# A change to a kernel

A Trainium2 kernel in raw Bass. Each change is traced through the code before it is run; then its result is given, and at the end why.

## The inputs

From the reference program:

~~~python
D_MODEL = 1024
BATCH = 1
SEQ = 256
DEPTH = 2
D_MIX = D_MODEL
CONV_W = D_MIX // 4
CONV_K = 31
POOL_W = D_MIX // 4
POOL_WINDOWS = (2, 4, 8, 16)
POOL_G = 4
POOL_GW = POOL_W // POOL_G
HEAD_DIM = 64
ATTN_W = D_MIX // 2
N_HEADS = ATTN_W // HEAD_DIM
IDX_HEADS = 4
IDX_DIM = 64
TOPK_MAX = 256
Q_BLOCK = 128
ROPE_THETA = 10000.0
PLE_DIM = 256
EPS = 1e-6
SPLITS = (CONV_W, CONV_W, CONV_W,
          POOL_W, POOL_W,
          ATTN_W, ATTN_W, ATTN_W, ATTN_W,
          IDX_HEADS * IDX_DIM, IDX_DIM, IDX_HEADS)
D_IN = 3 * CONV_W + 2 * POOL_W + 4 * ATTN_W + IDX_HEADS * IDX_DIM + IDX_DIM + IDX_HEADS
CTX_LEN = 256
GRID_W = 64
NEG_INF = -1e30
GLA_HEADS = 6
GLA_DK = 32
GLA_DV = 64
GLA_LOWRANK = 16
GLA_TAU = 16.0
GLA_CHUNK = 16
ROPE_BASE = 10000.0
SC_WIDTH = 256
SC_GROUPS = 4
NA_HEADS = 6
NA_DH = 64
NA_WIN_ROWS = 8
NA_WIN_COLS = 16
FFN_DIM = 2816
GLA_QK = GLA_HEADS * GLA_DK
GLA_V = GLA_HEADS * GLA_DV
NA_W = NA_HEADS * NA_DH
_drawn_inputs = setup_inputs
def setup_inputs(seed=0):
    out = dict(first_inputs(seed))
    for name, value in second_inputs(seed + 1).items():
        if name != "x":
            out[name + "_2"] = value
    return out
def setup_inputs(seed=0):
    import zlib
    import numpy as np
    out = dict(_drawn_inputs(seed))
    spreads = {}
    factors = {'conv_dw_b': 4.73,
     'conv_ln_b': 8.0,
     'conv_pw_b': 5.814,
     'pool_b': 6.271,
     'gla_wg2_fw_2': 2.916,
     'gla_bg_fw_2': 8.0,
     'gla_wg2_bw_2': 2.872,
     'gla_bg_bw_2': 8.0,
     'gla_norm_g_2': 6.386,
     'sc_conv_b_2': 8.0,
     'na_rpb_2': 64.0,
     'ffn_conv_b_2': 7.119,
     'norm_ffn_g_2': 2.962}
    for name, (base, spread) in spreads.items():
        noise = np.random.default_rng([zlib.crc32(name.encode()), seed]).standard_normal(out[name].shape)
        drawn = base * np.exp(spread * noise) if base else spread * noise
        out[name] = __import__('jax').numpy.asarray(drawn.astype(out[name].dtype))
    for name, factor in factors.items():
        out[name] = (out[name] * factor).astype(out[name].dtype)
    return out
~~~

## The kernel

This version passes the check below. Parts that the changes do not touch are left out, as marked.

~~~python
from contextlib import ExitStack
import numpy as np
import concourse.bass as bass
from concourse import mybir
F32 = mybir.dt.float32
F32R = mybir.dt.float32r
ALU = mybir.AluOpType
ACT = mybir.ActivationFunctionType
AX_X = mybir.AxisListType.X
P = 128
T = 256
TC = 512
# ... lines 13 to 15 left out
KS = D // P
DEPTH = 2
# ... lines 18 to 48 left out
FFN = 2816
FT = FFN // P
# ... lines 51 to 60 left out
def param_columns():
    cols, at = {}, 0
    def add(name, n):
        nonlocal at
        cols[name] = at
        at += n
    for l in range(DEPTH):
        for name, n in (("norm", KS), ("bin", NZ1), ("dww", 2 * CONV_K), ("dwb", 2), ("lng", 2), ("lnb", 2),
                        ("pwb", 2), ("poolb", 2), ("pools", 2), ("bv", 4)):
            add(f"{name}{l}", n)
    add("fin1", KS)
    for l in range(DEPTH):
        for name, n in (("nmix", KS), ("nffn", KS), ("bada", 48), ("glag", 1), ("scw", 6), ("scbias", 2),
                        ("fw", 3 * 2 * FT), ("fb", 2 * FT)):
            add(f"{name}{l}", n)
    add("fin2", KS)
    add("cvec", 2 * KS)
    return cols, at
# ... lines 79 to 89 stand in the diff
    widths, native, beside = [], [], []
    def add(ws, unsplit=False):
        widths.extend(ws)
        native.extend([unsplit] * len(ws))
    def rows(units):
        beside.extend([(len(widths) + AHEAD, ROW)] * units)
    def dots(units):
        beside.extend([(len(widths) + AHEAD, DOT)] * units)
    for l in range(DEPTH):
        add([UNIT] * 4)
        for t in range(NZ1):
            add([UNIT], t >= NATIVE_FROM)
# ... lines 102 to 116 stand in the diff
        for m in range(KS):
            add([UNIT, UNIT, 6 * P])
            dots(DOTS_DOWN[m] if l == 0 else 0)
    order = []
    for w in range(len(widths)):
        order.extend([kind for at, kind in beside if at == w] + [w])
    return widths, native, order
WIDTHS, NATIVE, ORDER = stream()
NW, NU = len(WIDTHS), len(ORDER)
W_AT = [ORDER.index(w) for w in range(NW)]
R_AT = [u for u in range(NU) if ORDER[u] == ROW]
D_AT = [u for u in range(NU) if ORDER[u] == DOT]
DOT_N = [2 if t < ROW_TILES + 4 else 1 for t in DOT_TILES for _ in range(4)]
SPLIT_W = [w for w in range(NW) if not NATIVE[w]]
SPLIT_NO = [sum(not x for x in NATIVE[:w]) for w in range(NW)]
# ... lines 132 to 141 left out
def build(nc, ws, prm, crep, cc, c1, c2, xt, ptin, mat1, wgp, nab, out):
    with ExitStack() as ctx:
# ... lines 144 to 158 left out
        MOD = sb(ctx, "MOD", [P, DEPTH, 48, 2])
        GM = sb(ctx, "GM", [P, KS, 2])
# ... lines 161 to 167 left out
        def prm_col(name, i=0, n=1):
            a = PC[name] + i
            return PRM[:, a:a + n]
# ... lines 171 to 236 left out
        SQ2 = sb(st, "SQ2", [P, KS, TC])
# ... lines 238 to 240 left out
        HHI = sb(st, "HHI", [P, FT, TC], F32R)
        HLO = sb(st, "HLO", [P, FT, TC], F32R)
# ... lines 243 to 256 left out
        def bl(ap, n):
            return ap.unsqueeze(2).broadcast_to([ap.shape[0], ap.shape[1], n])
# ... lines 259 to 306 left out
        def items2(uc):
            return [(pr, qt, T if own else TC, own) for pr in range(NAH // 2) for own in ((False, True) if uc else (False,))
                    for qt in range(TT)]
        def ends_pair(it, uc=False):
            return it[1] == TT - 1 and it[3] == uc
        SH1, SC1, G1, SH2, SC2, G2 = (KS * i for i in range(6))
# ... lines 313 to 339 left out
        def _(pool):
# ... lines 341 to 345 left out
            for l in range(DEPTH):
# ... lines 347 to 355 left out
                nc.gpsimd.tensor_tensor(PB[:], prm_col(f"poolb{l}", 0, 2), prm_col(f"pools{l}", 0, 2), ALU.mult).then_inc(S("pb_ready"), 1)
# ... lines 357 to 399 left out
        def _(pe):
# ... lines 401 to 411 left out
            def rows(b, s0=0, s1=KS, at=0, tiles=1):
                if s0 == 0 and at == 0 and b in held:
                    pe.wait_ge(*held[b])
                for s in range(s0, s1):
                    u = R_AT[me.r]
                    if s % 2 == 0:
                        pe.wait_ge(S(f"raw{u % RAW}"), 16 * (u // RAW + 1))
                    g = 32 * (s % 4)
                    ins = nc.tensor.matmul(bank[b][g:g + 32, :], CV2[:, s, 8 - 2 * at:40 - 2 * at],
                                           RAWB[:, u % RAW, (s % 2) * 512:(s % 2 + 1) * 512],
                                           start=(s < 4 and at == 0), stop=(s >= 4 and at == tiles - 1))
                    if s % 2 == 1:
                        ins.then_inc(S("row_done"), 1)
                        me.r += 1
            def columns(b, tiles=1):
                pe.wait_ge(S("rows_copied"), me.nth("rows_copied"))
                for j in range(4):
                    ins = nc.tensor.matmul(bank[b][:, 2 * tiles * j:2 * tiles * (j + 1)], ROWS[:, j * P:(j + 1) * P],
                                           cst("sel")[:, 0:2 * tiles], start=True, stop=True)
                ins.then_inc(S("cols_ready"), 1)
                read_by(b, "mod_done")
# ... lines 433 to 575 left out
            def attention(items, score, p, pt_bank, out, uc=False, between=None):
                n = len(items)
                for i in range(n + 3):
# ... lines 579 to 604 left out
                    if i >= 3:
# ... lines 606 to 614 left out
                        if ends_pair(it, uc):
# ... lines 616 to 645 left out
            for l in range(DEPTH):
# ... lines 647 to 787 left out
                for t in range(NZ1):
# ... lines 789 to 796 left out
                    if t in ROWS1:
                        i = ROWS1.index(t)
                        pe.wait_ge(S("c_ready"), 1)
                        rows(5, 4 * (i % 2), 4 * (i % 2) + 4, i // 2, 2)
                    if t == ROW_GROUP_AT:
                        columns(5, 2)
# ... lines 803 to 831 left out
                ple()
                ple()
                fm_side_by_side(2, T, x_lat, "wo_freed", "y_split", Y_ORDER, 6, conv_mix)
                for m in range(2, KS):
                    fm(KS, T, x_lat, "wo_freed")
                fm_side_by_side(2, T, x_mid, "gate_freed", "h_split")
                for m in range(2, KS):
                    fm(KS, T, x_mid, "gate_freed")
                    if l > 0 and m in (4, 6):
                        weighted_sums(m - 4)
            me.seen["z_freed"] = NZ1 * DEPTH
            me.seen["t_ready"] = KS * (DEPTH + 1)
            for l in range(DEPTH):
                uc = l < DEPTH - 1
                n, rhs = (TC, x_all) if uc else (T, x_lat)
                seqs = 2 if uc else 1
# ... lines 848 to 858 stand in the diff
                        pe.wait_ge(*held[b])
                    ins = nc.tensor.matmul(bank[b][:, 0:T], c2v("perm"), ZB[:, t, 0:T], start=True, stop=True)
                    ins.then_inc(S("rot_ready"), 1)
                    read_by(b, "rot_freed")
                def gates(i):
                    q, d, b = i // 2, i % 2, GATE_BANK[i]
                    if b in held:
                        pe.wait_ge(*held[b])
                    r = slice(32 * d, 32 * d + 17)
                    for t in range(2):
                        ins = nc.tensor.matmul(bank[b][:, t * 192:(t + 1) * 192],
                                               ZB[r, Z2["glr"], (2 * q + t) * P:(2 * q + t + 1) * P], WG[r, :],
                                               start=True, stop=True)
                    ins.then_inc(S("gate_ready"), 1)
                    read_by(b, "g_ready")
                def beside_values(u):
# ... lines 875 to 906 left out
                def turn_keys():
                    pe.wait_ge(S("kx_ready"), me.nth("kx_ready"))
                    for j in range(3):
# ... lines 910 to 912 left out
                        for k in (0, 1, 2, 3) if uc else (0, 2, 3):
# ... lines 914 to 916 left out
                def states():
                    pe.wait_ge(S("kt_copied"), me.nth("kt_copied", 3))
                    for j in range(2):
# ... lines 920 to 922 left out
                        for q in range(seqs):
# ... lines 924 to 937 left out
                    for d in range(2):
                        r = slice(64 * d, 64 * d + 64)
                        for q in range(seqs):
# ... lines 941 to 947 left out
                def gated_tile(i):
                    pe.wait_ge(S("qd_ready"), me.nth("qd_ready"))
                    for j in range(3):
# ... lines 951 to 953 left out
                        for c in range(NCH):
                            ins = nc.tensor.matmul(bank[b][key_rows(j, c), c * P:(c + 1) * P], keys(j, c, 2 * seqs)[:, i, :],
# ... lines 956 to 995 left out
                def output_means():
                    if 4 in held:
                        pe.wait_ge(*held[4])
                    for k in range(3):
                        pe.wait_ge(S("osq_ready"), me.nth("osq_ready"))
                        for i in range(2 * seqs):
# ... lines 1002 to 1005 left out
                def output_scales():
                    pe.wait_ge(S("ors_ready"), me.nth("ors_ready"))
                    for k in range(3):
# ... lines 1009 to 1011 left out
                        for i in range(2 * seqs):
# ... lines 1013 to 1018 left out
                for i, name in enumerate(TILES2):
                    lat = name in LAT_ONLY and not uc
# ... lines 1021 to 1023 left out
                    if l == 0 and i in ROWS2:
                        h = ROWS2.index(i)
                        rows(7, 4 * h, 4 * h + 4)
                    if l == 0 and i == NFIRST - 1:
                        columns(7)
# ... lines 1029 to 1036 left out
                for i in range(2 * seqs):
                    gated_tile(i)
                pe.wait_ge(S("af_ready"), me.nth("af_ready", 2))
                for pr in range(3):
                    ins = gated_latent(pr)
                    if not uc:
                        ins.then_inc(S("gpv_done"), 1)
                        read_by(O_BANK[pr], "og_read")
                if uc:
                    pe.wait_ge(S("af_ready"), me.nth("af_ready", 2))
                    for pr in range(3):
                        ins = gated_context(pr)
                        ins.then_inc(S("gpv_done"), 1)
                        read_by(O_BANK[pr], "og_read")
                def end_of_gated(i):
                    if i == 0:
# ... lines 1053 to 1061 stand in the diff
                    return nc.tensor.matmul(bk[:, 0:nk], ZB[half(e), Z2["nq"] + pr, o + qt * P:o + (qt + 1) * P],
                                            ZB[half(e), Z2["nk"] + pr, o:TC], start=True, stop=True)
                def pv2(j, it, bk):
                    pr, qt, nk, own = it
                    o, k0 = (T, 2) if own else (0, 0)
                    for kt in range(nk // P):
                        for e in range(2):
                            h = 2 * pr + e
                            ins = nc.tensor.matmul(bk[half(e), o + qt * P:o + (qt + 1) * P],
                                                   V2[:, k0 + kt, VW + h * 64:VW + (h + 1) * 64],
                                                   PT2[:, j % 2, e, kt * P:(kt + 1) * P], start=(kt == 0), stop=(kt == nk // P - 1))
                    return ins
                attention(items2(uc), score2, L2, lambda e: (4 + e, 0), pv2, uc, end_of_gated)
                pe.wait_ge(S("y_split"), me.nth("y_split", 5))
# ... lines 1076 to 1089 stand in the diff
                    fm(FT, n, lambda s: (HHI[:, s, 0:n], HLO[:, s, 0:n]), "wo_freed", "hid_split" if m == 0 else None)
                    stats_behind(m, n, SQF)
            spread_scales("r_tok", "r_spread")
        @block.scalar
        def _(act):
            me = Side(act, "act")
            split = 0
            def A(out, in_, func=ACT.Copy, **kw):
                return nc.scalar.activation(out, in_, func, **kw)
            def split_to(n):
                nonlocal split
                while split < min(n, NW):
                    u, k, w = W_AT[split], SPLIT_NO[split], WIDTHS[split]
                    split += 1
                    if NATIVE[split - 1]:
                        continue
# ... lines 1106 to 1121 left out
            def shift_hi(l, n, shift, rests=()):
                for s in range(KS):
# ... lines 1124 to 1126 left out
                    for c in range(n // T):
                        w = slice(c * T, (c + 1) * T)
                        ins = A(NHI[:, s, w], TB2[:, s, w], ACT.Identity, bias=MOD[:, l, shift + s, c:c + 1])
                    ins.then_inc(S("xh_ready"), 1)
            def copy_rows(b, tiles=1):
                me.r += tiles * ROW_U
                act.wait_ge(S("row_done"), me.r)
                if made_rows[0] > 0:
                    act.wait_ge(S("cols_ready"), me.nth("cols_ready"))
                made_rows[0] += 1
                A(ROWS[:], bank[b][:]).then_inc(S("rows_copied"), 1)
# ... lines 1138 to 1144 left out
            def residual(n, units, sq):
                ring = sq.shape[1]
                for m in range(KS + 2):
                    if m < KS:
                        rest(units)
                    if m >= 3 and m % 2 == 1 and m < KS:
                        act.wait_ge(S("wo_freed"), me.nth("wo_freed", 2))
                        if m - 3 >= ring:
                            act.wait_ge(S("sq_used"), 2 * summed[0] + (m - 5) // 2)
                        squares(n, sq, m - 3, min(m - 3, ring - 2))
                    if m >= KS:
                        act.wait_ge(S("wo_freed"), me.nth("wo_freed"))
                        if m == KS and m - 2 >= ring:
                            act.wait_ge(S("sq_used"), 2 * summed[0] + (m - 4) // 2)
                        k = min(KS, ring) - 2 + m - KS
                        A(sq[:, k, 0:n], X[:, m - 2, 0:n], ACT.Square).then_inc(S("sq_ready"), 1)
                summed[0] += 1
                me.tile += KS
            def unscaled_hi(l, s):
                A(NHI[:, s, 0:T], X[:, s, 0:T], ACT.Identity, scale=prm_col(f"norm{l}", s)).then_inc(S("xh_ready"), 1)
# ... lines 1165 to 1168 left out
            def softmax(items, lbuf, ptbuf, stb, scale, done, together, between=None):
                n = len(items)
                for i in range(n + 2):
                    if i < n:
                        k, nk = i % 3, items[i][2]
                        act.wait_ge(S("l_ready"), me.nth("l_ready"))
                        for e in range(2):
                            A(lbuf[:, k, e, 0:nk], lbuf[:, k, e, 0:nk], ACT.Exp, bias=stb[:, k, 1, e:e + 1], scale=scale,
# ... lines 1177 to 1197 left out
            for l in range(DEPTH):
# ... lines 1199 to 1219 left out
                for t in range(TT):
                    made_values(t, TT)
                    A(V1[:, t, :], bank[6 + t][:], ACT.Identity, scale=GR[:, 3, t:t + 1]).then_inc(S("v_freed"), 1)
                if l == 0:
                    act.wait_ge(S("ld_prm"), 16)
                    act.wait_ge(S("cv_zeroed"), 1)
                    A(CV2[:, :, 8:10], prm_col("cvec", 0, 2 * KS).rearrange("p (s c) -> p s c", c=2), ACT.Silu).then_inc(S("c_ready"), 1)
                def attend(k):
# ... lines 1228 to 1235 left out
                    if k < n:
                        s, nk = k % 3, ITEMS1[k][2]
                        act.wait_ge(S("l_ready"), me.nth("l_ready"))
                        for e in range(2):
                            A(L1[:, s, e, 0:nk], L1[:, s, e, 0:nk], ACT.Exp, bias=ST1[:, s, 1, e:e + 1], scale=HD ** -0.5,
# ... lines 1241 to 1243 left out
                        for e in range(2):
                            A(L1[:, s, e, 0:nk], L1[:, s, e, 0:nk], ACT.Identity, scale=ST1[:, s, 3, e:e + 1]).then_inc(S("p_ready"), 1)
                def beside(t):
# ... lines 1247 to 1254 left out
                def out(i):
                    for pr in (2 * i, 2 * i + 1):
                        ins = A(OB[:, pr, :], bank[6 + i][:, pr % 2 * T:(pr % 2 + 1) * T], ACT.Identity, bias=prm_col(f"bv{l}", pr))
# ... lines 1258 to 1264 left out
                for t in range(UNDIVIDED):
                    rest()
                    act.wait_ge(S("zr_ready"), me.nth("zr_ready"))
                    A(Z[:, t, :], Z[:, t, :], ACT.Identity, bias=prm_col(f"bin{l}", t)).then_inc(S("z_freed"), 1)
                    beside(t)
                for t in range(UNDIVIDED, NZ1):
# ... lines 1271 to 1275 left out
                    A(Z[:, t, :], bank[t % 4 if t < ATTEND_FROM - 1 else t % 2][:, 0:T], ACT.Identity,
                      bias=prm_col(f"bin{l}", t)).then_inc(S("z_freed"), 1)
# ... lines 1278 to 1280 left out
                    if t == ROW_GROUP_AT - 1:
                        copy_rows(5, 2)
                    beside(t)
# ... lines 1284 to 1291 left out
                    if INDEX_AT <= t < INDEX_AT + 4:
                        for i in (2 * (t - INDEX_AT), 2 * (t - INDEX_AT) + 1):
# ... lines 1294 to 1297 left out
                            A(RL[:, i % 2, 0:nk], bank[6 + i % 2][:, 0:nk], ACT.Relu, scale=HD ** -0.5).then_inc(S("idx_freed"), 1)
# ... lines 1299 to 1311 left out
                    if t == 22:
                        act.wait_ge(S("pw_ready"), me.nth("pw_ready"))
                        act.wait_ge(S("pb_ready"), l + 1)
                        for m in range(2):
                            ins = A(YP[:, m, :], bank[5][:, m * T:(m + 1) * T], ACT.Identity, bias=PB[:, m:m + 1],
                                    scale=prm_col(f"pools{l}", m))
# ... lines 1318 to 1344 left out
                for k in range(2):
                    ins = A(CV[:, k, :], CV[:, k, :], ACT.Silu, bias=prm_col(f"lnb{l}", k), scale=prm_col(f"lng{l}", k))
                ins.then_inc(S("conv_silu"), 1)
                for m in range(2):
                    act.wait_ge(S("pw_ready"), me.nth("pw_ready"))
                    A(CT[:, m, :], bank[6 + m][:, 0:T], ACT.Identity, bias=prm_col(f"pwb{l}", m)).then_inc(S("pw_freed"), 1)
# ... lines 1351 to 1359 left out
                for m in range(KS + 2):
# ... lines 1361 to 1367 left out
                        squares(T, Y1, m - 3, m - 3)
                    if l == 0 and m >= 2:
                        unscaled_hi(1, m - 2)
                    if l > 0 and m < KS:
                        act.wait_ge(S("tc_ready"), m + 1)
                        A(NHI[:, m, T:TC], TBC[:, m, :], ACT.Identity, bias=MOD[:, 0, SH1 + m, 1:2]).then_inc(S("xh_ready"), 1)
            rest()
            guess(GR[:, 0, :], GR[:, 2, :], "ms_eps")
            act.wait_ge(S("x_split"), me.nth("x_split", KS * DEPTH))
            act.wait_ge(S("y_split"), me.nth("y_split", KS * DEPTH))
            act.wait_ge(S("pw_freed"), 2 * DEPTH)
            me.seen["z_freed"] = NZ1 * DEPTH
            for l in range(DEPTH):
                uc = l < DEPTH - 1
                n = TC if uc else T
# ... lines 1383 to 1389 stand in the diff
                    for b in range(4):
                        t = (b + 2) % 4 if l == 0 and v == 0 else b
                        made_values(b, 4)
                        A(V2[:, t, v * VW:(v + 1) * VW], bank[b][:, 0:VW]).then_inc(S("v_freed"), 1)
                def gate_abs(i):
                    act.wait_ge(S("gate_ready"), me.nth("gate_ready"))
                    A(gate_part(GTA, i), bank[GATE_BANK[i]][:, 0:VW].rearrange("p (t k) -> p t k", t=2),
                      ACT.Abs).then_inc(S("act_chain"), 1)
                def tile(i):
                    unit()
                    name = TILES2[i]
                    w = T if name in LAT_ONLY and not uc else TC
                    z, g = ZB[:, i, 0:w], bank[me.next_tile()][:, 0:w]
                    if name == "glr":
                        ins = A(z, g, ACT.Identity, bias=cst("glrone"))
                    elif name == "gqa":
                        ins = A(z, g, scale=GDK ** -0.5)
                    elif name == "gqk":
                        ins = A(z, g, ACT.Identity, scale=cst("qsc"))
                    elif name == "nq":
                        ins = A(z, g, scale=64 ** -0.5)
# ... lines 1411 to 1419 left out
                def cross_exponentials():
                    act.wait_ge(S("ref_ready"), me.nth("ref_ready"))
                    act.wait_ge(S("pads_set"), l + 1)
                    for j, d, r in SETS:
                        for q in range(seqs):
# ... lines 1425 to 1427 left out
                            A(KX[r, j, q * P:(q + 1) * P], BG[r, j, far:far + P], ACT.Exp, scale=-1.0, bias=MR[r, j, 16 + q:17 + q])
                    for j in range(3):
                        A(KX[:, j, T:TC], BG[:, j, T:TC], ACT.Exp, scale=-1.0, bias=MR[:, j, 18:19])
# ... lines 1431 to 1434 left out
                def key_exponentials(j):
                    act.wait_ge(S("ek_centred"), me.nth("ek_centred"))
                    a, b = ((0, 320), (320, 672), (672, 1184))[j]
                    A(EK[:, a * 2 * seqs:b * 2 * seqs], EK[:, a * 2 * seqs:b * 2 * seqs], ACT.Exp).then_inc(S("ex_ready"), 1)
# ... lines 1439 to 1441 left out
                if l == 0:
                    for s in range(KS):
# ... lines 1444 to 1446 left out
                        A(NHI[:, s, 0:T], TB2[:, s, 0:T], ACT.Identity, bias=MOD[:, l, SH1 + s, 0:1]).then_inc(S("xh_ready"), 1)
# ... lines 1448 to 1453 left out
                for i in range(NFIRST):
                    tile(i)
                    if l == 0 and i == ROWS2[1]:
                        copy_rows(7)
# ... lines 1458 to 1464 left out
                A(GTA, GTA, ACT.Exp, scale=-1.0).then_inc(S("act_chain"), 1)
# ... lines 1466 to 1468 left out
                for i in range(NFIRST, NZ2):
# ... lines 1470 to 1488 left out
                    if i == 14:
                        for j in range(3):
                            act.wait_ge(S("kt_ready"), me.nth("kt_ready"))
                            for a, b in ((0, TC),) if uc else ((0, P), (T, TC)):
# ... lines 1493 to 1498 left out
                def end_of_gated(i):
                    if i == 0:
                        guess(GS[:, 0, 0:12 * seqs], GS[:, 2, 0:12 * seqs], "oms_eps")
                    if i == 1:
                        act.wait_ge(S("sc_ready"), me.nth("sc_ready", 2))
                        for k in range(2):
                            A(NHI[:, 3 + k, 0:n], ZB[:, Z2["scx"] + k, 0:n]).then_inc(S("xh_ready"), 1)
                    if i == 3:
                        for k in range(3):
                            output_hi(k)
                def done2(it):
                    if ends_pair(it, uc):
                        k = it[0]
                        A(OY[:, k, 0:n], bank[6 + k % 2][:, 0:n]).then_inc(S("o_freed"), 1)
                        act.wait_ge(S("o_freed"), me.nth("o_freed"))
                        A(NHI[:, 5 + k, 0:n], OY[:, k, 0:n]).then_inc(S("xh_ready"), 1)
# ... lines 1515 to 1526 stand in the diff
                    if p < FT:
                        for w in range(2):
                            unit()
                            j = w * FT + p
                            if w == 0 and p >= 3:
                                act.wait_ge(S("hid_split"), me.nth("hid_split"))
                            A(CF[:, w, p % 3, 0:n], bank[me.next_tile()][:, 0:n], ACT.Identity,
                              bias=prm_col(f"fb{l}", j), scale=prm_col(f"fw{l}", 2 * FT + j)).then_inc(S("centre_ready"), 1)
                    if 1 <= p < FT + 1:
                        act.wait_ge(S("up_freed"), me.nth("up_freed", 2))
                        A(CF[:, 0, (p - 1) % 3, 0:n], CF[:, 0, (p - 1) % 3, 0:n], ACT.Silu).then_inc(S("fsilu_ready"), 1)
                    if l == 0 and p == 1:
                        act.wait_ge(S("ld_crep"), 16)
                        A(CREP[:], CREP[:], ACT.Silu).then_inc(S("crep_ready"), 1)
                    if p >= 2:
# ... lines 1542 to 1544 left out
                residual(n, 3, SQF)
            guess(GR[:, 0, 0:TT], GR[:, 2, 0:TT], "ms_eps")
        @block.vector
        def _(dve):
# ... lines 1549 to 1601 left out
            def unscaled_lo(l, s):
                dve.wait_ge(S("xh_ready"), me.nth("xh_ready"))
                V.scalar_tensor_tensor(NLO[:, s, 0:T], X[:, s, 0:T], prm_col(f"norm{l}", s), NHI[:, s, 0:T].bitcast(F32),
# ... lines 1605 to 1609 left out
            def modulation(b, tiles=1):
                l, first = taken[0] // ROW_TILES, 4 * (taken[0] % ROW_TILES)
                taken[0] += tiles
                dve.wait_ge(S("cols_ready"), me.nth("cols_ready"))
                for i in range(tiles):
                    at = slice(first + 4 * i, first + 4 * i + 4)
                    made = bank[b][:, 0:8 * tiles].rearrange("p (j r c) -> p j r c", j=4, c=2)[:, :, i, :]
                    ins = V.tensor_tensor(MOD[:, l, at, :], made, bl(prm_col(f"bada{l}", at.start, 4), 2), ALU.add)
                ins.then_inc(S("mod_done"), 1)
            taken = [0]
            def dot():
                k = me.nth("dot") - 1
                u, tile = D_AT[k], DOT_TILES[k // 4]
# ... lines 1623 to 1626 left out
                for c in range(DOT_N[k]):
                    if k > 0 or c > 0:
                        dve.wait_ge(S("dot_summed"), me.nth("dot_summed"))
                    V.tensor_tensor_reduce(out=DP[:], in0=RAWB[:, u % RAW, :], in1=CREP[:, c, :], scale=1.0,
                                                 scalar=prm_col(f"bada{l}", at), op0=ALU.mult, op1=ALU.add,
                                                 accum_out=MOD[:, l, at, c:c + 1]).then_inc(S("dot_summed"), 1)
            def softmax(items, bias, lbuf, stb, scale, together, between=None):
                n = len(items)
                for i in range(n + 1):
                    if i < n:
# ... lines 1637 to 1640 left out
                        for e in range(2):
                            V.tensor_tensor_reduce(out=lbuf[:, k, e, 0:nk], in0=bank[(2 * i + e) % 3][:, 0:nk], in1=bias(items[i], e),
                                                   scale=1.0, scalar=-3.0e38, op0=ALU.add, op1=ALU.max,
                                                   accum_out=stb[:, k, 0, e:e + 1]).then_inc(S("s_freed"), 1)
                        dve.wait_ge(S("s_freed"), me.nth("s_freed", 2))
                        V.tensor_scalar(stb[:, k, 1, :], stb[:, k, 0, :], -scale, None, ALU.mult).then_inc(S("l_ready"), 1)
# ... lines 1647 to 1665 left out
            for l in range(DEPTH):
# ... lines 1667 to 1680 left out
                for s in range(KS + 1):
# ... lines 1682 to 1685 left out
                    if s < KS:
                        V.scalar_tensor_tensor(Y1[:, s, :], X[:, s, 0:T], prm_col(f"norm{l}", s), MS1[:, 3, :],
# ... lines 1688 to 1695 left out
                if l == 0:
                    dve.wait_ge(S("ld_prm"), 16)
                    V.scalar_tensor_tensor(PICK2[:, :, 3], prm_col("fin1", 0, KS), 1.0 / D, prm_col("fin1", 0, KS),
# ... lines 1699 to 1741 left out
                def taps(k0, k1):
                    for k in range(k0, k1):
                        for m in range(2):
                            w, src = prm_col(f"dww{l}", m * CONV_K + k), UP[:, m, k:k + T]
                            if k == 0:
                                ins = V.tensor_scalar(CV[:, m, :], src, w, prm_col(f"dwb{l}", m), ALU.mult, ALU.add)
# ... lines 1748 to 1758 left out
                def attend(k):
                    n = len(ITEMS1)
                    if k < n:
# ... lines 1762 to 1765 left out
                        for e in range(2):
                            V.tensor_tensor_reduce(out=L1[:, s, e, 0:nk], in0=bank[2 + e][:, 0:nk], in1=MB[:, qt, 0:nk],
                                                   scale=1.0, scalar=-3.0e38, op0=ALU.add, op1=ALU.max,
# ... lines 1769 to 1783 left out
                for t in range(NZ1):
# ... lines 1785 to 1792 left out
                    if t == ROW_GROUP_AT + 1:
                        modulation(5, 2)
# ... lines 1795 to 1860 left out
                if l > 0:
                    V.scalar_tensor_tensor(GM[:], MOD[:, 0, SC1:SC1 + KS, :], 1.0, bl(prm_col("nmix0", 0, KS), 2),
                                           ALU.add, ALU.mult).then_inc(S("dve_chain"), 1)
                    dve.wait_ge(S("dve_chain"), me.nth("dve_chain"))
                    V.tensor_tensor(GF[:], GM[:, :, 0], prm_col("fin1", 0, KS), ALU.mult).then_inc(S("gf_made"), 1)
                    dve.wait_ge(S("rc_copied"), 1)
                me.tile += KS
                for m in range(KS):
                    if l > 0:
                        V.scalar_tensor_tensor(TBC[:, m, :], X[:, m, T:TC], GM[:, m, 1:2], RC[:],
# ... lines 1871 to 1882 left out
                for m in range(KS):
# ... lines 1884 to 1892 left out
                    if l > 0:
                        dve.wait_ge(S("xh_ready"), me.nth("xh_ready"))
                        V.scalar_tensor_tensor(NLO[:, m, T:TC], TBC[:, m, :], MOD[:, 0, SH1 + m, 1:2], NHI[:, m, T:TC].bitcast(F32),
# ... lines 1896 to 1909 left out
            me.seen["r_spread"] = DEPTH + 1
            dve.wait_ge(S("r_spread"), DEPTH + 1)
            me.seen["t_ready"] = KS * DEPTH
            for s in range(KS + 1):
                if s == 4:
                    rest()
                if s < KS:
                    V.scalar_tensor_tensor(TB2[:, s, 0:T], X[:, s, 0:T], GF[:, s:s + 1], bank[4][:, 0:T],
                                           ALU.mult, ALU.mult).then_inc(S("t_ready"), 1)
                if s >= 1:
                    dve.wait_ge(S("xh_ready"), me.nth("xh_ready"))
                    dve.wait_ge(S("t_ready"), me.nth("t_ready"))
                    V.scalar_tensor_tensor(NLO[:, s - 1, 0:T], TB2[:, s - 1, 0:T], MOD[:, 0, SH1 + s - 1, 0:1],
                                           NHI[:, s - 1, 0:T].bitcast(F32), ALU.add, ALU.subtract).then_inc(S("x_split"), 1)
            for s in range(KS):
# ... lines 1925 to 1931 stand in the diff
                    if s in rests:
                        rest()
                    for c in range(n // T):
                        w = slice(c * T, (c + 1) * T)
                        if s < KS:
                            ins = V.scalar_tensor_tensor(TB2[:, s, w], X[:, s, w], GM[:, s, c:c + 1], bank[4][:, w], ALU.mult, ALU.mult)
                    if s < KS:
                        ins.then_inc(S("t_ready"), 1)
                    if s >= 1:
                        dve.wait_ge(S("xh_ready"), me.nth("xh_ready"))
                        dve.wait_ge(S("t_ready"), me.nth("t_ready"))
                        for c in range(n // T):
                            w = slice(c * T, (c + 1) * T)
                            ins = V.scalar_tensor_tensor(NLO[:, s - 1, w], TB2[:, s - 1, w], MOD[:, l, shift + s - 1, c:c + 1],
                                                         NHI[:, s - 1, w].bitcast(F32), ALU.add, ALU.subtract)
                        ins.then_inc(S("x_split"), 1)
            def residual(l, n, gate, units, sq, dots=(), beside=None):
                for m in range(KS):
                    rest(units)
                    for _ in range(dots[m] if dots else 0):
                        dot()
                    if m == 2 and beside is not None:
                        beside()
                    add_squares(m, n, sq)
                    dve.wait_ge(S("unit_done"), me.u)
                    b = bank[me.next_tile()]
                    for c in range(n // T):
                        w = slice(c * T, (c + 1) * T)
                        ins = V.scalar_tensor_tensor(X[:, m, w], b[:, w], MOD[:, l, gate + m, c:c + 1], X[:, m, w],
                                                     ALU.mult, ALU.add)
                    ins.then_inc(S("wo_freed"), 1)
            def seq(ap, n):
                return ap.rearrange("p (s t) -> p s t", t=T)
            dve.wait_ge(S("x_new"), me.nth("x_new", KS * (DEPTH + 1)))
            for l in range(DEPTH):
                uc = l < DEPTH - 1
                n = TC if uc else T
                seqs = 2 if uc else 1
                nt = 2 * seqs
                if uc:
                    rest(2)
                else:
# ... lines 1974 to 1980 stand in the diff
                    V.tensor_tensor(AM[:, 0:T], bank[4 + t][:, 0:T], c2v("sin"), ALU.mult).then_inc(S("rot_freed"), 1)
                    V.tensor_tensor(z, z, c2v("cos"), ALU.mult).then_inc(S("dve_chain"), 1)
                    dve.wait_ge(S("rot_freed"), me.nth("rot_freed"))
                    dve.wait_ge(S("dve_chain"), me.nth("dve_chain"))
                    V.tensor_tensor(z, z, AM[:, 0:T], ALU.add).then_inc(S("rope_done"), 1)
                    dve.wait_ge(S("rope_done"), me.nth("rope_done"))
                def short_conv(k):
                    a, x = ZB[:, Z2["scc"] + k, 0:n], ZB[:, Z2["scx"] + k, 0:n]
                    V.tensor_tensor(a, a, x, ALU.mult).then_inc(S("dve_chain"), 1)
                    dve.wait_ge(S("dve_chain"), me.nth("dve_chain"))
                    w = [prm_col(f"scw{l}", 2 * tap + k) for tap in range(3)]
                    V.tensor_scalar(x, a, w[1], prm_col(f"scbias{l}", k), ALU.mult, ALU.add).then_inc(S("dve_chain"), 1)
                    dve.wait_ge(S("dve_chain"), me.nth("dve_chain"))
                    a, y = seq(a, n), seq(x, n)
                    V.scalar_tensor_tensor(y[:, :, 1:], a[:, :, :-1], w[0], y[:, :, 1:], ALU.mult, ALU.add).then_inc(S("dve_chain"), 1)
# ... lines 1996 to 2012 left out
                def centre_keys(j):
                    dve.wait_ge(S("pads_set"), l + 1)
                    for js, d, r in SETS:
                        if js != j:
                            continue
                        for c in range(NCH):
# ... lines 2019 to 2022 left out
                            ins = V.tensor_tensor(o[:, :, k] if j > 0 and o.shape[2] == P else o, bl(m, w),
                                                  BG[r, j, 0:n].rearrange("p (i t) -> p i t", t=P)[:, :, k], ALU.subtract)
                    ins.then_inc(S("ek_centred"), 1)
                def cross_products():
                    dve.wait_ge(S("ex_ready"), me.nth("ex_ready"))
                    dve.wait_ge(S("qk_folded"), l + 1)
                    for j, d, r in SETS:
                        q, k = ZB[r, Z2["gqk" if j == 2 else "gqa"], 0:n], (K45[r, 0:n] if j == 2 else ZB[r, Z2["gka"], 0:n])
                        if j == 2:
                            qx = QX[r, 512:1024].rearrange("p (q t) -> p q t", t=T)[:, 0:seqs, P * (1 - d):P * (2 - d)]
                        else:
                            qx = QX[r, j * T:(j + 1) * T].rearrange("p (q t) -> p q t", t=P)[:, 0:seqs, :]
                        V.tensor_tensor(qx, qx, q.rearrange("p (q t) -> p q t", t=T)[:, :, P * (1 - d):P * (2 - d)], ALU.mult)
                        kx = KX[r, j, 0:T].rearrange("p (q t) -> p q t", t=P)[:, 0:seqs, :]
# ... lines 2037 to 2059 left out
                def keep_own_heads():
                    dve.wait_ge(S("sc_ready"), me.nth("sc_ready", 2))
                    for j in range(2):
                        dve.wait_ge(S("st_ready"), me.nth("st_ready"))
                        V.tensor_tensor(SZ[:, 512 * j:512 * j + T * seqs].rearrange("p (q v) -> p q v", v=T),
                                        bank[4 + j][:, 0:T * seqs].rearrange("p (q v) -> p q v", v=T), bc(c2v("bd4"), seqs),
# ... lines 2066 to 2070 left out
                    kinds = slice(0, 3, 1 if uc else 2)
                    V.tensor_tensor(SZ[:, 1536:1920].rearrange("p (q v) -> p q v", v=P)[:, kinds, :],
                                    bank[6][:, 0:384].rearrange("p (q v) -> p q v", v=P)[:, kinds, :],
                                    bc(c2v("bd2"), 1 + seqs), ALU.mult).then_inc(S("sz_ready"), 1)
# ... lines 2075 to 2093 left out
                def output(k):
                    z = ZB[:, Z2["r"] + k, 0:n]
                    dve.wait_ge(S("osq_ready"), me.nth("osq_ready"))
                    V.scalar_tensor_tensor(z, bank[O_BANK[k]][:, 0:n], prm_col(f"glag{l}"), z,
# ... lines 2098 to 2111 left out
                if l == 0:
                    modulation(7)
# ... lines 2114 to 2167 left out
                            output_lo(k)
                dve.wait_ge(S("nb_zeroed"), l + 1)
                def bias2(it, e):
                    pr, qt, nk, own = it
                    if own:
                        return NB[:, pr % 2, e, qt, T:TC]
                    if qt == 0 and e == 0:
                        loaded = (2, 1)[pr % 2] * l + pr // 2 + 1
                        dve.wait_ge(S(f"ld_nb{pr % 2}"), 32 * loaded)
                    return NB[:, pr % 2, e, qt, :]
                if l == 0:
                    me.seen["s_freed"] = 2 * len(ITEMS1) * DEPTH
                softmax(items2(uc), bias2, L2, ST2, 1.0, False, end_of_gated)
                for k in range(3):
                    dve.wait_ge(S("xh_ready"), me.nth("xh_ready"))
# ... lines 2183 to 2194 stand in the diff
                            rest()
                            if l == 0 and 2 * p + w in DOTS_UP:
                                dot()
                            dve.wait_ge(S("unit_done"), me.u)
                            dve.wait_ge(S("centre_ready"), me.nth("centre_ready"))
                            b = seq(bank[me.next_tile()][:, 0:n], n)
                            y = seq(CF[:, w, p % 3, 0:n], n)
                            j = w * FT + p
                            V.scalar_tensor_tensor(y[:, :, 1:], b[:, :, :-1], prm_col(f"fw{l}", j),
                                                   y[:, :, 1:], ALU.mult, ALU.add).then_inc(S("dve_chain"), 1)
                            dve.wait_ge(S("dve_chain"), me.nth("dve_chain"))
                            V.scalar_tensor_tensor(y[:, :, :-1], b[:, :, 1:], prm_col(f"fw{l}", 4 * FT + j),
                                                   y[:, :, :-1], ALU.mult, ALU.add).then_inc(S("up_freed"), 1)
                    if 1 <= p < FT + 1:
                        k = (p - 1) % 3
                        dve.wait_ge(S("fsilu_ready"), me.nth("fsilu_ready"))
                        V.tensor_tensor(CF[:, 1, k, 0:n], CF[:, 1, k, 0:n], CF[:, 0, k, 0:n], ALU.mult).then_inc(S("hid_ready"), 1)
                    if p >= 2:
                        dve.wait_ge(S("hh_ready"), me.nth("hh_ready"))
                        V.tensor_tensor(HLO[:, p - 2, 0:n], CF[:, 1, (p - 2) % 3, 0:n],
                                        HHI[:, p - 2, 0:n].bitcast(F32), ALU.subtract).then_inc(S("hid_split"), 1)
                dve.wait_ge(S("up_freed"), me.nth("up_freed", 2 * FT))
                dve.wait_ge(S("hid_ready"), me.nth("hid_ready", FT))
                if l == 0:
                    dve.wait_ge(S("dot_summed"), sum(DOT_N[:4]))
# ... lines 2220 to 2226 stand in the diff
                V.scalar_tensor_tensor(X[:, s, 0:T], X[:, s, 0:T], prm_col("fin2", s), bank[4][:, 0:T],
                                       ALU.mult, ALU.mult).then_inc(S("x_new"), 1)
def fm_units(w, cols):
    cols = np.asarray(cols)
    t = np.zeros((w.shape[0], P), np.float32)
    ok = cols >= 0
    t[:, :len(cols)][:, ok] = w[:, cols[ok]]
    t = t.reshape(-1, P, P).transpose(1, 0, 2)
    return [t[:, s:s + 8].reshape(P, -1) for s in range(0, t.shape[1], 8)]
def tm_units(w):
    t = w.reshape(KS, P, -1).transpose(1, 0, 2)
    return [t[:, s:s + 2].reshape(P, -1) for s in range(0, KS, 2)]
def columns1():
    o = np.cumsum([0, 256, 256, 256, 256, 256, 512, 512, 512, 512, 256, 64, 4])
    val, glu, cg, pin, pg, q, k, v, ag, qi, ki, wi = o[:12]
# ... lines 2242 to 2326 left out
def kernel(**inp):
# ... lines 2328 to 2343 left out
    for i in range(DEPTH * ROW_TILES):
        l, c = i // ROW_TILES, i % ROW_TILES * 512
        w = a["w_ada_2"][l][:, c:c + 512]
        if i in DOT_TILES:
# ... lines 2348 to 2364 left out
    for l in range(DEPTH):
# ... lines 2366 to 2373 left out
        for m in range(2 * FT):
# ... lines 2375 to 2422 left out
~~~

## The check

Each version is built for the chip and then run in the instruction-level simulator with its race detector on. The run must end, and the outputs must be finite and agree with the reference within bounds. A version can fail by a data race, a semaphore race, a deadlock, NaN or inf, wrong values, a read of memory that it has not written, or a refusal by the build. The simulator fills memory that was never written with NaN and refuses most reads of bytes that still belong to an earlier tile.

## Change 1, to the kernel above

~~~diff
--- before.py
+++ after.py
@@ -79,11 +79,11 @@
 PC, NPC = param_columns()
 ROW_U = 4
 ROW_TILES = 12
-BESIDE_ROWS = (5, 4)
+BESIDE_ROWS = 5
 ROWS2 = (0, 2)
-DOT_TILES = range(11, 18)
-DOTS_UP = range(5, 2 * FT, 3)
-DOTS_DOWN = (3, 2, 2, 2, 2, 2, 2, 0)
+DOT_TILES = range(11, 24)
+DOTS_UP = [m for m in range(5, 2 * FT) if m % 3]
+DOTS_DOWN = (4, 4, 4, 4, 4, 4, 2, 0)
 RAW, SPL, AHEAD = 4, 3, 2
 ROW, DOT = -1, -2
 def stream():
@@ -102,15 +102,14 @@
             rows(2 if t in ROWS1 else 0)
         add([UNIT] * (2 + KS + KS))
     for l in range(DEPTH):
-        rows(ROW_U if l > 0 else 0)
         add([2 * VW] * 4)
         for i in range(NFIRST):
             add([UNIT])
             rows(2 if l == 0 and i in ROWS2 else 0)
         add([2 * VW] * 4 + [UNIT] * (NZ2 - NFIRST))
-        rows(BESIDE_ROWS[l] * ROW_U)
+        rows(BESIDE_ROWS * ROW_U if l == 0 else 0)
         add([UNIT] * KS)
-        rows(ROW_U)
+        rows(ROW_U if l == 0 else 0)
         for m in range(2 * FT):
             add([UNIT])
             dots(l == 0 and m in DOTS_UP)
@@ -848,11 +847,9 @@
                 if l == 0:
                     first_values()
                 else:
-                    rows(7)
                     spread_scales("r_tok", "r_spread", NTOK)
                     held[4] = (S("t_ready"), me.nth("t_ready", KS))
                     tm(4, VW, "x_split")
-                    columns(7)
                 def rotate(t):
                     b = 4 + t
                     if b in held:
@@ -1053,9 +1050,9 @@
                         output_means()
                     if i == 2:
                         output_scales()
-                    h = i - (3 if uc else 1)
-                    if 0 <= h < 2 * BESIDE_ROWS[l]:
-                        rows(3, 4 * (h % 2), 4 * (h % 2) + 4, h // 2, BESIDE_ROWS[l])
+                    h = i - 3
+                    if uc and 0 <= h < 2 * BESIDE_ROWS:
+                        rows(3, 4 * (h % 2), 4 * (h % 2) + 4, h // 2, BESIDE_ROWS)
                 def score2(it, e, bk):
                     pr, qt, nk, own = it
                     o = T if own else 0
@@ -1076,14 +1073,16 @@
                 me.from_bank_0()
                 for m in range(KS):
                     fm(KS, n, rhs, "wo_freed", "y_split" if m == 0 else None, 5)
-                    if m == 1:
-                        columns(3, BESIDE_ROWS[l])
+                    if uc and m == 1:
+                        columns(3, BESIDE_ROWS)
                     stats_behind(m, n, SQ2)
-                rows(5)
+                if uc:
+                    rows(5)
                 spread_scales("r_tok", "r_spread", n // P)
                 held[4] = (S("t_ready"), me.nth("t_ready", KS))
                 fm_side_by_side(AHEAD, n, rhs, "up_freed", "x_split")
-                columns(5)
+                if uc:
+                    columns(5)
                 for m in range(AHEAD, 2 * FT):
                     fm(KS, n, rhs, "up_freed")
                 for m in range(KS):
@@ -1383,7 +1382,6 @@
                 seqs = 2 if uc else 1
                 if l > 0:
                     guess(GR[:, 0, :], GR[:, 2, :], "ms_eps")
-                    copy_rows(7)
                     shift_hi(l, TC, SH1, (2, 5))
                     act.wait_ge(S("x_split"), me.nth("x_split", KS))
                 def values(v):
@@ -1515,12 +1513,14 @@
                 if l == 0:
                     act.wait_ge(S("o_freed"), me.nth("o_freed", 2 * DEPTH))
                 softmax(items2(uc), L2, PT2, ST2, 1.0, done2, False, end_of_gated)
-                copy_rows(3, BESIDE_ROWS[l])
+                if uc:
+                    copy_rows(3, BESIDE_ROWS)
                 act.wait_ge(S("y_split"), me.nth("y_split", KS))
                 me.from_bank_0()
                 residual(n, 1, SQ2)
                 guess(GR[:, 0, 0:n // P], GR[:, 2, 0:n // P], "ms_eps")
-                copy_rows(5)
+                if uc:
+                    copy_rows(5)
                 shift_hi(l, n, SH2)
                 act.wait_ge(S("x_split"), me.nth("x_split", KS))
                 for p in range(FT + 2):
@@ -1925,7 +1925,8 @@
                 V.scalar_tensor_tensor(X[:, s, 0:T], X[:, s, 0:T], prm_col("fin1", s), bank[4][:, T:TC],
                                        ALU.mult, ALU.mult).then_inc(S("x_new"), 1)
             def modulate(l, n, gain, shift, scale, rests=()):
-                V.scalar_tensor_tensor(GM[:], MOD[:, l, scale:scale + KS, :], 1.0, bl(prm_col(gain, 0, KS), 2),
+                seqs = n // T
+                V.scalar_tensor_tensor(GM[:, :, 0:seqs], MOD[:, l, scale:scale + KS, 0:seqs], 1.0, bl(prm_col(gain, 0, KS), seqs),
                                        ALU.add, ALU.mult).then_inc(S("dve_chain"), 1)
                 dve.wait_ge(S("dve_chain"), me.nth("dve_chain"))
                 for s in range(KS + 1):
@@ -1974,7 +1975,6 @@
                     stats(TC)
                     modulate(l, TC, f"nmix{l}", SH1, SC1, (2, 5))
                     rest(2)
-                    modulation(7)
                 def rope(t):
                     z = ZB[:, t, 0:T]
                     dve.wait_ge(S("rot_ready"), me.nth("rot_ready"))
@@ -2183,12 +2183,12 @@
                     V.tensor_tensor(NLO[:, 5 + k, 0:n], OY[:, k, 0:n], NHI[:, 5 + k, 0:n].bitcast(F32),
                                     ALU.subtract).then_inc(S("y_split"), 1)
                 me.from_bank_0()
-                residual(l, n, G1, 1, SQ2, beside=lambda: modulation(3, BESIDE_ROWS[l]))
+                residual(l, n, G1, 1, SQ2, beside=(lambda: modulation(3, BESIDE_ROWS)) if uc else None)
                 dve.wait_ge(S("wo_freed"), me.nth("wo_freed", KS))
                 stats(n)
                 modulate(l, n, f"nffn{l}", SH2, SC2)
                 for p in range(FT + 2):
-                    if p == 2:
+                    if uc and p == 2:
                         modulation(5)
                     if p < FT:
                         for w in range(2):
@@ -2220,7 +2220,6 @@
                 residual(l, n, G2, 3, SQF, DOTS_DOWN if l == 0 else ())
                 if l == 0:
                     dve.wait_ge(S("dot_summed"), sum(DOT_N))
-                    taken[0] += len(DOT_TILES)
                 dve.wait_ge(S("wo_freed"), me.nth("wo_freed", KS))
             stats(T)
             for s in range(KS):
~~~

### Trace

**Step 1. Hunks in order.**
- Constants: `BESIDE_ROWS` becomes the integer 5, `DOT_TILES` runs 11..23, and `DOTS_UP` and `DOTS_DOWN` grow.
- `stream()`: the three row groups of layer 1 in the second pass go. ORDER, R_AT, D_AT and the RAWB slots shift.
- PE, start of layer 1: `rows(7)` and `columns(7)` go (bank 7, `row_done`, `cols_ready`).
- PE `end_of_gated`: rows into bank 3 only under `uc`.
- PE output projection: `columns(3, ...)`, `rows(5)`, `columns(5)` only under `uc`.
- ACT: `copy_rows(7)` goes, and `copy_rows(3, ...)` and `copy_rows(5)` are under `uc` (ROWS, `rows_copied`).
- DVE `modulate`: GM and MOD are sliced to `n // T` columns.
- DVE: `modulation(7)` of layer 1 goes, and bank 3 and 5 modulations are under `uc`.
- DVE: `taken[0] += len(DOT_TILES)` goes.

**Step 2. Does every modulation tile still have one writer?** There are 24 tiles, 12 per layer, four columns each. Row units: the group used by `rows(5, 4 * (i % 2), ..., i // 2, 2)` gives two tiles in each of two layers, so 16 units. ROWS2 gives 4, the beside group gives 5 × 4 = 20, and the next group gives 4. That is 44 units, or 11 tiles, 0..10. On DVE `taken` goes 0, 2, 4, then `modulation(7)` to 5, `modulation(3, 5)` to 10, `modulation(5)` to 11. Tile 10 has `first` = 40. Dots then cover 11..23, so nothing needs the removed increment of `taken`.

**Step 3. Do dot units and dot calls agree?** `DOTS_UP` holds 5..43 without multiples of 3: 39 − 13 = 26. `DOTS_DOWN` sums to 4·6 + 2 = 26. The total of 52 is 13 × 4, which matches `DOT_TILES[k // 4]` for k = 0..51. The last is k = 51, tile 23. `dots(l == 0 and m in DOTS_UP)` multiplies a list by a bool, giving one or none. DVE calls under `if l == 0 and 2 * p + w in DOTS_UP`; m = 43 is p = 21, w = 1, inside `p < FT`.

**Step 4. Can the denser dots block the four-slot RAWB ring?** A dot of up step m is placed before weight m + 3, after weight m + 2. DVE calls `rest()` and then `dot()` in that step. The body of `rest` is left out; with AHEAD = 2 the placement matches splitting through m + 2 first. First trip, m = 5: the dot lies between up weights 7 and 8. Middle, m = 22: between 24 and 25. Last, m = 43: between down weights 1 and 2, before any down dot.

In the down stage a step takes three weights, and its dots lie before weight 3m + 5. At m = 0 four dots follow weight 4; at m = 6 two dots lie before weight 23 of 24, so none falls off the stream. Four consecutive dots fill the ring, but each is consumed by DVE with no need for a later weight: `for _ in range(dots[m] if dots else 0): dot()` runs before the `unit_done` wait. PE needs weights 3m..3m+2 for step m, and those precede the dots. ACT at step m splits in `rest(units)` before waiting for older `wo_freed`. No circular wait appears among the printed lines. The loader's slot waits are left out.

**Step 5. Are dot results complete before use?** Gate tile 11 is layer 0, columns 44..47, read by the G2 residual. `sum(DOT_N[:4])` = 8, and these four dots are at m = 5, 7, 8, 10, so the wait is met. Tiles 11..15 make two columns (40 increments) and 16..23 make one (32), total 72. `dve.wait_ge(S("dot_summed"), sum(DOT_N))` ends layer 0 before DVE reads layer 1. This matters because the Trainium skill's VectorE page says queue order alone does not make a same-engine read of a fresh pointer scalar safe. The wait is on completion. Every preceding dot also waits for its predecessor before DP is rewritten.

**Step 6. Is an unwritten second column read?** `DOT_N` is 2 only when t < 16. Layer 1 tiles 12..15 are columns 0..15, SH1 and SC1, used with TC: both columns exist. Tiles 16..23 are G1, SH2, SC2, G2 with only column 0. `modulate(l, n, f"nffn{l}", SH2, SC2)` at layer 1 has n = T, so seqs = 1 and it reads `MOD[:, l, scale:scale + KS, 0:seqs]`. The old full-width read would have touched column 1; the slice prevents that. `GM[:, s, c:c + 1]`, the residual and `shift_hi` all loop over `range(n // T)`, so c = 0 only. `bl(..., 1)` has shape [128, 8, 1], as do GM and MOD; all lie in SBUF. The local `seqs` is assigned before any use in that function.

**Step 7. Does ACT still see MOD of layer 1 in order?** SH2 formerly came from `modulation`; now dots write it. DVE waits for 72, later issues the TB2 operations and increments `t_ready`. The wait inside `shift_hi` is in left-out lines. On the printed lines, the SH1 tiles 12 and 13 already travelled this dot path in the earlier version; the new SH2 tiles complete before the same DVE wait, so they precede any layer 1 `t_ready`.

**Step 8. Do row counters stay paired?** PE calls `columns` in both first-pass layers, then for banks 7, 3 and 5: five times. ACT makes five `copy_rows`, with widths 2, 2, 1, 5, 1, so `me.r` ends at 44. DVE makes five modulations, matching `mod_done` in `read_by`. All second-pass ones share `l == 0` or `uc`, true exactly for l = 0. `h = i - 3` keeps layer 0's rows at i = 3..12, within the 15 attention trips.

**Step 9. Did a removed wait protect something else?** At layer 1 ACT loses the `row_done` and `cols_ready` waits, and these covered ROWS, which is no longer written. X squares still follow `wo_freed`, and splitting NHI still follows `t_ready`, which DVE reaches only after all `wo_freed`. Banks 3, 5 and 7 lose their row writes in layer 1, and later users take the `held` entry left by the last real reader. `held` is filled by `read_by(b, "mod_done")` only where a matching modulation remains.

**Step 10. Host data and space.** Host packing tests `if i in DOT_TILES`, so tiles 18..23 switch form along with the kernel; the merging lines are left out. No buffer changes shape. CREP still becomes ready at p = 1, before the first dot at p = 2.

**Step 11. Weighing.** No fault stands. The riskiest new access is the layer 1 nffn gain and shift read from single-column dots; `MOD[:, l, scale:scale + KS, 0:seqs]` together with the wait for 72 closes it. Residual doubt lies in the unseen loader and host packing under the denser dots. The forecast is a pass.

Verdict before the run: it passes the check (chance of passing: 88 in 100).

### Result

The version passed the check. It also gave the right result on a Trainium2 chip.

## Why change 1 passed

A near version read memory that it had not written, or went out of bounds:

~~~text
RuntimeError: Attempt to read data for sbuf tensor MOD (id: 14) accessed memory that's partially uninitialized
~~~

From that version to this one:

~~~diff
--- before.py
+++ after.py
@@ -1926,5 +1926,6 @@
                                        ALU.mult, ALU.mult).then_inc(S("x_new"), 1)
             def modulate(l, n, gain, shift, scale, rests=()):
-                V.scalar_tensor_tensor(GM[:], MOD[:, l, scale:scale + KS, :], 1.0, bl(prm_col(gain, 0, KS), 2),
+                seqs = n // T
+                V.scalar_tensor_tensor(GM[:, :, 0:seqs], MOD[:, l, scale:scale + KS, 0:seqs], 1.0, bl(prm_col(gain, 0, KS), seqs),
                                        ALU.add, ALU.mult).then_inc(S("dve_chain"), 1)
                 dve.wait_ge(S("dve_chain"), me.nth("dve_chain"))
~~~

The riskiest point is column 1 of layer 1's modulation. `DOT_TILES = range(11, 24)` hands tiles 16 to 23 to `dot()`. `DOT_N = [2 if t < ROW_TILES + 4 else 1 ...]` gives a tile two columns only below 16, so tiles 16 to 23 (G1, SH2, SC2 and G2 of layer 1) get `MOD[:, 1, at, 0:1]` and nothing in column 1.

In layer 1 the feed-forward call is `modulate(l, n, f"nffn{l}", SH2, SC2)` with n = T. The version that passes sets `seqs = n // T`, which is 1, and reads `MOD[:, l, scale:scale + KS, 0:seqs]`. Later uses loop over `range(n // T)`, so they stop at column 0 too. The call with `nmix` and TC still needs both columns; its tiles 12 to 15 have both.

The near version differs only in that read. It took `MOD[:, l, scale:scale + KS, :]` into `GM[:]`, and the run stopped with "sbuf tensor MOD ... partially uninitialized". The message names the tensor, not the instruction; the two versions differ only in `modulate`, and of its calls only the layer 1 `nffn` one (SC2, tiles 20 and 21) reads columns that were never written. In the kernel before the change, tiles 18 to 23 came from `modulation`, which writes both columns, so the same full read was safe there.

The rule comes from the check and the message: memory that a VectorE operation such as this one reads must have been written.

The trace in hindsight. Step 6 decided it: it found the missing column, the full-width read that would have met it, and the slice that avoids it. The near version's message bears this out. Recounted: 44 row units, 26 + 26 = 52 dots, 40 + 32 = 72 increments and 15 attention trips all hold.

Step 4 on the loader, step 7 on the wait inside `shift_hi`, step 9 on the remaining waits and step 10 on packing and on the order of CREP before the first dot rest partly on left-out lines. The simulator pass settles those doubts for this version under the check, and the run on the chip gave the right result as well.

To carry over. When a producer is changed to write fewer columns of a shared buffer, check every reader that takes the full width, even one whose later use needs only the columns still written.
